# A change to a kernel

A Trainium2 kernel in raw Bass for eight cores. Each change is traced through the code before it is run; then its result is given, and at the end why.

## The inputs

From the reference program:

~~~python
D_MODEL = 1024
BATCH = 8
SEQ = 8192
DEPTH = 1
HEAD_DIM = 64
N_Q_HEADS = 8
N_KV_HEADS = 2
GQA_GROUP = N_Q_HEADS // N_KV_HEADS
D_ATTN = N_Q_HEADS * HEAD_DIM
D_KV = N_KV_HEADS * HEAD_DIM
D_CONV = D_MODEL - D_ATTN
D_MIX = D_ATTN + D_CONV
D_IN = D_ATTN + 2 * D_KV + 3 * D_CONV
WINDOW = 128
BLOCK = 128
CONV_WIDTH = 3
D_FF = 2816
ROPE_THETA = 10000.0
EPS = 1e-6
N_MOD = 6
def setup_inputs(seed: int = 0) -> dict:
    key = jax.random.key(seed)
    ks = jax.random.split(key, 20)
    f32 = jnp.float32
    nrm = lambda k, shape, scale: (jax.random.normal(k, shape, f32) * scale)
    gain = lambda k, shape: 1.0 + 0.05 * jax.random.normal(k, shape, f32)
    L = DEPTH
    return {
        "x": jax.random.normal(ks[0], (BATCH, SEQ, D_MODEL), f32),
        "c": jax.random.normal(ks[1], (BATCH, D_MODEL), f32),
        "positions": jnp.arange(SEQ, dtype=jnp.int32)[None, :]
                     + jax.random.randint(ks[2], (BATCH, 1), 0, 4096, dtype=jnp.int32),
        "ada_w": nrm(ks[3], (L, D_MODEL, N_MOD * D_MODEL), 0.5 * D_MODEL ** -0.5),
        "ada_b": nrm(ks[4], (L, N_MOD * D_MODEL), 0.02),
        "norm1_g": gain(ks[5], (L, D_MODEL)),
        "w_in": nrm(ks[6], (L, D_MODEL, D_IN), D_MODEL ** -0.5),
        "b_in": nrm(ks[7], (L, D_IN), 0.02),
        "conv_w": nrm(ks[8], (L, CONV_WIDTH, D_CONV), CONV_WIDTH ** -0.5),
        "attn_sinks": nrm(ks[9], (L, N_Q_HEADS), 0.5),
        "out_norm_attn_g": gain(ks[10], (L, D_ATTN)),
        "out_norm_conv_g": gain(ks[11], (L, D_CONV)),
        "w_o": nrm(ks[12], (L, D_MIX, D_MODEL), D_MIX ** -0.5),
        "norm2_g": gain(ks[13], (L, D_MODEL)),
        "w_up": nrm(ks[14], (L, D_MODEL, 2 * D_FF), D_MODEL ** -0.5),
        "ffn_conv_w": nrm(ks[15], (L, CONV_WIDTH, D_FF), CONV_WIDTH ** -0.5),
        "ffn_conv_b": nrm(ks[16], (L, D_FF), 0.02),
        "w_down": nrm(ks[17], (L, D_FF, D_MODEL), D_FF ** -0.5),
        "final_norm_g": gain(ks[18], (D_MODEL,)),
    }
~~~

## The kernel

This version passes the check below. Parts that the changes do not touch are left out, as marked.

~~~python
import math
from contextlib import ExitStack
import numpy as np
import concourse.bass as bass
import concourse.mybir as mybir
from concourse.bass_utils import run_bass_kernel_spmd
F32 = mybir.dt.float32
BF16 = mybir.dt.bfloat16
I32 = mybir.dt.int32
AF = mybir.ActivationFunctionType
ALU = mybir.AluOpType
D = 1024
DFF = 2816
NJ = DFF // 128
T = 512
EPS = 1e-6
C1 = 6.28125
C2 = 2 * math.pi - 6.28125
NWI = 2
NWU = 4
# ... lines 21 to 26 stand in the diff
def staged(n, names, cost):
    for t in range(n + len(names) - 1):
        for s in range(len(names) - 1, -1, -1):
# ... lines 30 to 35 stand in the diff
    yield "rope_b", 0
    yield None, 2.0
    yield "trig", 0
# ... lines 39 to 41 left out
    yield "rstd1", 0
    yield None, 2.0
# ... lines 44 to 57 stand in the diff
    yield "rstd2", 0
    yield None, 2.0
# ... lines 60 to 70 stand in the diff
            yield "ldx", t - 1
        if 1 <= t < NJ + 1:
            yield "val", t - 1
            yield "conv", t - 1
        if 2 <= t < NJ + 2:
            yield "silu", t - 2
# ... lines 77 to 82 stand in the diff
            yield "dn_ev", ph * 4 + tt
            if tt % 2 == 1:
# ... lines 85 to 124 left out
def psum_uses(order):
    count = [0] * 8
    uses = {}
# ... lines 128 to 134 stand in the diff
    ring = [5, 6, 4]
    for n, c, i in order:
        if n == "tr1":
            use((n, c, i), 4 + i)
        elif n == "win":
# ... lines 140 to 150 left out
        elif n in ("atr", "wo"):
# ... lines 152 to 162 left out
def build_nc(S):
    NCH = S // T
    nc = bass.Bass("TRN2", target_bir_lowering=False)
    order = schedule(NCH)
    uses = psum_uses(order)
    def din(name, shape, dt=F32):
        return nc.dram_tensor(name, shape, dt, kind="ExternalInput").ap()
    x_d = din("x", [S, D])
    pos_d = din("pos", [1, S], I32)
    ccol_d = din("ccol", [128, 8])
    adaw_d = din("ada_w", [D, 6 * D])
# ... lines 174 to 177 left out
    winl_d = din("w_in_l", [9, 128, 8 * 256])
# ... lines 179 to 183 left out
    wo_d = din("w_o", [D, D])
    wupl_d = din("w_up_l", [NJ, 128, 8 * 256])
    fcw_d = din("fcw", [128, NJ * 3])
    fcb_d = din("fcb", [128, NJ])
    wdn_d = din("w_down", [DFF, D])
    gfin_d = din("gfin", [1, D])
# ... lines 190 to 194 left out
    ws_bf = nc.dram_tensor("ws_bf", [9 + NJ, 128, 8 * 256], BF16, kind="Internal").ap()
    wdn_bf = nc.dram_tensor("wdn_bf", [DFF, D], BF16, kind="Internal").ap()
    with ExitStack() as stack:
        def sb(name, shape, dt=F32):
            return stack.enter_context(nc.sbuf_tensor("sb_" + name, shape, dt))
        def sem(name):
            return stack.enter_context(nc.semaphore(name))
        ps = [stack.enter_context(nc.psum_tensor(f"ps{i}", [128, 512], F32)) for i in range(8)]
        psb = [p[:].bitcast(BF16) for p in ps]
        xin = [sb(f"xin{i}", [128, 4, D]) for i in range(2)]
        hTm = sb("hTm", [128, 8, T], BF16)
# ... lines 206 to 212 stand in the diff
        kz = [[sb(f"kz{s}{g}", [128, T], BF16) for g in range(2)] for s in range(2)]
        posi = sb("posi", [128, T], I32)
        cosT = sb("cosT", [128, T])
        sinT = sb("sinT", [128, T])
# ... lines 217 to 229 stand in the diff
        ysq = [sb(f"ysq{i}", [128, T], BF16) for i in range(4)]
        ang, kf, rr, absr = xs_sb[0], xs_sb[1], cbuf[0], cbuf[1]
        yT = sb("yT", [128, 8, T], BF16)
        a1b = [sb(f"a1b{i}", [128, T]) for i in range(NA1)]
        fT = sb("fT", [128, NJ, T], BF16)
# ... lines 235 to 244 left out
        junk_m = cbuf[1][:].bitcast(BF16)
        junk_f = a1b[1][:].bitcast(BF16)
# ... lines 247 to 253 stand in the diff
        n2g = sb("n2g", [128, 8])
        a1c = sb("a1c", [128, 8])
# ... lines 256 to 266 stand in the diff
        sinks_b = sb("sinks_b", [128, 8])
        esink = sb("esink", [128, 8])
        gcat = sb("gcat", [128, 8])
        fcw = sb("fcw", [128, NJ * 3])
# ... lines 271 to 293 stand in the diff
        d_pos = sem("d_pos")
        d_wi = [sem(f"d_wsi{i}") for i in range(NWI)]
        d_wu = [sem(f"d_wsu{i}") for i in range(NWU)]
# ... lines 297 to 306 stand in the diff
        s_sqa = sem("act_sq_attn")
        s_sq3 = sem("act_sq_final")
# ... lines 309 to 321 left out
        v_seq = sem("dve_seq")
# ... lines 323 to 325 left out
        def freed(key):
            b, n = uses[key]
            return ps_free[b], n + 1
# ... lines 329 to 334 stand in the diff
            def start_use(key):
                b, n = uses[key]
                if n > 0:
# ... lines 338 to 364 stand in the diff
                    for kc in (2 * i, 2 * i + 1):
                        for tt in range(4):
                            col = (kc % 2) * T + tt * 128
                            ins = e.transpose(pb[:, col:col + 128], xn[tt][:, kc * 128:(kc + 1) * 128], ident_b[:])
                    ins.then_inc(full, 1)
# ... lines 370 to 377 stand in the diff
                    for kc in range(8):
                        if i < 17:
                            ins = e.matmul(p[:, :], lhsT=buf[:, kc, (i % 2) * 128:(i % 2 + 1) * 128], rhs=hTm[:, kc, :],
                                           start=kc == 0, stop=kc == 7)
                        else:
                            tt = i - 17
                            ins = e.matmul(p[:, 0:128], lhsT=hTm[:, kc, tt * 128:(tt + 1) * 128], rhs=buf[:, kc, 128:256],
# ... lines 385 to 398 left out
                elif n == "sc":
                    if i == 0:
                        e.wait_ge(s_qk, 5 * (c + 1))
                    for k, (g, kb) in enumerate(score_tiles(c, i)):
# ... lines 403 to 406 left out
                        p, _, full = start_use((n, c, i * 4 + k))
# ... lines 408 to 414 stand in the diff
                        e.wait_ge(*freed(("win", c, 20)))
                    for k in range(len(tiles)):
                        e.wait_ge(*freed(("sc", c, i * 4 + k)))
                    for g in range(2):
                        p, _, full = start_use((n, c, i * 2 + g))
# ... lines 420 to 429 left out
                elif n == "atr":
                    e.wait_ge(s_ynb, 4 * c + i + 1)
                    _, pb, full = start_use((n, c, i))
                    for j in range(4):
                        ins = e.transpose(pb[:, j * 128:(j + 1) * 128], ynb[i % 2][:, j * 128:(j + 1) * 128], ident_b[:])
                    ins.then_inc(full, 1)
                elif n == "wo":
                    tt, h = divmod(i, 2)
# ... lines 438 to 444 stand in the diff
                        ins = e.matmul(p[:, :], lhsT=yT[:, kc, tt * 128:(tt + 1) * 128], rhs=Wo_sb[:, kc, h * 512:(h + 1) * 512],
                                       start=kc == 0, stop=kc == 7)
# ... lines 447 to 454 stand in the diff
                    off = 0 if n == "gate" else 128
                    p, _, full = start_use((n, c, i))
                    for kc in range(8):
                        ins = e.matmul(p[:, :], lhsT=wsu[k % NWU][:, kc, off:off + 128], rhs=hTf[:, kc, :],
                                       start=kc == 0, stop=kc == 7)
                    ins.then_inc(full, 1)
                elif n == "dn":
                    ph, j0 = divmod(i, NJ)
                    j1 = min(j0 + DNB, NJ)
                    for tt in range(4):
                        if j0 == 0:
                            start_use(("dn", c, ph * 4 + tt))
                        for j in range(j0, j1):
                            k = (c * 2 + ph) * NJ + j
                            if tt == 0:
# ... lines 470 to 476 stand in the diff
                            elif tt == 3:
                                ins.then_inc(s_wd, 1)
# ... lines 479 to 490 stand in the diff
                    e.activation(out=sinT[:], in_=rr[:], func=AF.Sin)
# ... lines 492 to 494 left out
                    e.activation(out=cosT[:], in_=absr[:], func=AF.Sin, bias=halfpi[:, 0:1], scale=-1.0).then_inc(s_trig, 1)
# ... lines 496 to 517 left out
                elif n == "sq3":
                    for tt in range(4):
                        e.wait_ge(*freed(("dn", c, tt)))
                        e.wait_ge(*freed(("dn", c, 4 + tt)))
                        if tt == 0:
                            e.wait_ge(*freed(("val", c, NJ - 1)))
                        else:
                            e.wait_ge(s_sq3, 4 * c + tt)
                        e.activation(out=junk_f, in_=xin[slot][:, tt, :], func=AF.Square, scale=1.0 / 32,
                                     accum_out=stt_[:, 8 + tt:9 + tt]).then_inc(s_sq3, 1)
# ... lines 528 to 534 stand in the diff
                    for kc in (2 * i, 2 * i + 1):
                        ins = e.activation(out=hT[:, kc, :], in_=psb[b][:, (kc % 2) * T:(kc % 2 + 1) * T],
                                           func=AF.Identity, bias=sh[:, kc:kc + 1], scale=ac[:, kc:kc + 1])
                    ins.then_inc(ps_free[b], 1)
                elif n == "win_ev" and i < 17:
                    key = ("win", c, i)
                    b, _ = uses[key]
# ... lines 542 to 581 left out
                elif n == "conv":
# ... lines 583 to 593 left out
                    e.activation(out=gcar[:, i, :], in_=ps[b][:, T - 2:T], func=AF.Copy).then_inc(s_car, 1)
                elif n == "silu":
                    k = c * NJ + i
                    e.wait_ge(*freed(("gate", c, i)))
                    if c > 0:
                        e.wait_ge(s_fix, k - NJ + 1)
                    e.activation(out=a1b[k % NA1][:], in_=a1b[k % NA1][:], func=AF.Silu).then_inc(s_silu, 1)
# ... lines 601 to 612 stand in the diff
            e.memset(expo[:, 0:4], -0.5)
# ... lines 614 to 618 left out
                    e.memset(kz[s][g][:], 0.0)
# ... lines 620 to 660 stand in the diff
                    e.tensor_copy(out=kf[:], in_=posi[:]).then_inc(v_seq, 1)
# ... lines 662 to 671 stand in the diff
                elif n == "rope_b":
                    e.wait_ge(v_seq, nv)
                    e.scalar_tensor_tensor(out=rr[:], in0=kf[:], scalar=-C1, in1=ang[:], op0=ALU.mult, op1=ALU.add).then_inc(v_seq, 1)
                    e.wait_ge(v_seq, nv + 1)
                    e.scalar_tensor_tensor(out=rr[:], in0=kf[:], scalar=-C2, in1=rr[:], op0=ALU.mult, op1=ALU.add).then_inc(v_seq, 1)
                    e.wait_ge(v_seq, nv + 2)
# ... lines 678 to 787 left out
                elif n == "conv":
# ... lines 789 to 792 left out
                    e.scalar_tensor_tensor(out=a1[:, 1:T], in0=ps[b][:, 0:T - 1], scalar=fcw[:, i * 3 + 1:i * 3 + 2],
                                           in1=a1[:, 1:T], op0=ALU.mult, op1=ALU.add).then_inc(v_seq, 1)
                    nv += 1
                    e.wait_ge(v_seq, nv)
                    e.scalar_tensor_tensor(out=a1[:, 2:T], in0=ps[b][:, 0:T - 2], scalar=fcw[:, i * 3:i * 3 + 1],
                                           in1=a1[:, 2:T], op0=ALU.mult, op1=ALU.add).then_inc(ps_free[b], 1)
                elif n == "mul":
                    k = c * NJ + i
# ... lines 801 to 809 stand in the diff
                    e.wait_ge(*filled(("dn", c, i)))
                    xc = xin[slot][:, tt, ph * 512:(ph + 1) * 512]
# ... lines 812 to 817 stand in the diff
        @block.gpsimd
        def _(e):
            np_ = 0
            def add_eps(cols, src, np_):
# ... lines 822 to 862 stand in the diff
                    k = c * NJ + i
                    if c > 0:
                        e.wait_ge(*freed(("gate", c, i)))
                        e.tensor_tensor(out=a1b[k % NA1][:, 0:2], in0=a1b[k % NA1][:, 0:2], in1=gfix[:, i, :],
                                        op=ALU.add).then_inc(s_fix, 1)
# ... lines 868 to 912 left out
        def _(e):
            def small(dst, src):
                e.dma_start(out=dst, in_=src).then_inc(d_small, 16)
# ... lines 916 to 919 left out
            small(bcol[:], bcol_d[:, :])
            small(bv_b[:], bv_d[0:1, :].partition_broadcast(128))
            small(cw[:], cw_d[:, :])
            small(sinks_b[:], sinks_d[0:1, :].partition_broadcast(128))
# ... lines 924 to 982 stand in the diff
                    issued["wi"] = max(issued["wi"], upto)
                elif n == "ldx" and 0 < c < NCH - 1:
                    e.wait_ge(d_out[(c + 1) % 2][i], 16 * ((c + 1) // 2))
                    t0 = (c + 1) * T + i * 256
                    e.dma_start(out=xin[(c + 1) % 2][:, i * 2:i * 2 + 2, :],
                                in_=x_d[t0:t0 + 256, :].rearrange("(t p) d -> p t d", p=128)).then_inc(d_x[(c + 1) % 2][i], 16)
                elif n == "val":
                    upto = min(c * NJ + i + NWU + 1, NJ * NCH)
                    for k in range(issued["wu"], upto):
# ... lines 992 to 998 stand in the diff
    return nc
# ... lines 1000 to 1042 left out
    gate = w_up[:, :DFF].reshape(8, 128, NJ, 128)
    val = w_up[:, DFF:].reshape(8, 128, NJ, 128)
# ... lines 1045 to 1088 left out
def kernel(x, c, positions, ada_w, ada_b, norm1_g, w_in, b_in, conv_w, attn_sinks, out_norm_attn_g, out_norm_conv_g,
           w_o, norm2_g, w_up, ffn_conv_w, ffn_conv_b, w_down, final_norm_g):
    x = np.asarray(x)
    B, S, _ = x.shape
    shared = _prep_shared(ada_w, ada_b, norm1_g, w_in, b_in, conv_w, attn_sinks, out_norm_attn_g, out_norm_conv_g, w_o,
                          norm2_g, w_up, ffn_conv_w, ffn_conv_b, w_down, final_norm_g)
    out, _ = run(x, np.asarray(c), np.asarray(positions), shared, B, S)
    return out.astype(np.float32)
~~~

## The check

Each version is built for the chip and then run in the instruction-level simulator with its race detector on. The run must end, and the outputs must be finite and agree with the reference within bounds. A version can fail by a data race, a semaphore race, a deadlock, NaN or inf, wrong values, a read of memory that it has not written, or a refusal by the build. The simulator fills memory that was never written with NaN and refuses most reads of bytes that still belong to an earlier tile. The race detector takes semaphore waits and drains, with what follows from them, as order. Queue order serves between TensorE's matmuls and transposes, except in the row-tile case below; on another engine it does not order a compute instruction's write after an earlier compute instruction's read, whatever the distance. It also counts as data races, when nothing orders them, two engines on one PSUM bank and 32-partition quadrant, reads included; two matmuls from different row tiles of one tiling mode into one bank and quadrant; and two Pool instructions in which different Q7 cores both read or both write the same 16 partitions, the cores being counted from each operand's start partition. A wait on an engine's compute instruction covers its earlier compute instructions. Most reads of SBUF or PSUM bytes last written under another tensor's name are refused, padding included.

## Change 1, to the kernel above

~~~diff
--- before.py
+++ after.py
@@ -21,6 +21,7 @@
 NA1 = 3
 NWD = 8
 DNB = 4
+NSG = 4
 A_KIND = ["q", "q", "q", "q", "k"] + ["xs", "gb", "gc"] * 4
 DELTA = 0.10
 MSPAN = 0.84
@@ -30,6 +31,19 @@
             if 0 <= t - s < n:
                 yield names[s], t - s
         yield None, cost
+def weight_units():
+    yield from (("ada", v, kc) for v in (0, 1) for kc in range(8))
+    yield from (("win", p, h) for p in range(9) for h in range(2))
+    yield from (("ada", 2, kc) for kc in range(8))
+    yield from (("wo", kc, 0) for kc in range(8))
+    yield from (("ada", v, kc) for v in (3, 4, 5) for kc in range(8))
+    yield from (("wup", j, h) for j in range(NJ) for h in range(2))
+    yield from (("wdn", j, 0) for j in range(NJ))
+UNITS = list(weight_units())
+def pieces(kind, i):
+    for u, (k, p, _) in enumerate(UNITS):
+        if k == kind and p == i:
+            yield "st", u
 def mixer_order(c):
     yield "rope_a", 0
     yield None, 2.0
@@ -44,14 +58,35 @@
     for i in range(4):
         yield "xn1", i
         yield None, 1.2
+    if c == 0:
+        for v in range(2):
+            yield from pieces("ada", v)
+            yield "ada", v
+        yield "mod", 0
     yield from staged(4, ["tr1", "ev1"], 2.2)
-    yield from staged(21, ["win", "win_ev"], 2.2)
+    if c == 0:
+        yield from pieces("win", 0)
+    for t in range(22):
+        if t >= 1:
+            yield "win_ev", t - 1
+        if t < 21:
+            yield "win", t
+        if c == 0 and t % 2 == 0 and t < 16:
+            yield from pieces("win", t // 2 + 1)
+        yield None, 2.2
     yield from staged(5, ["rope_mm", "rope_ev"], 1.8)
     yield "css", 0
     yield None, 1.2
     yield "rcs", 0
     yield None, 1.2
-    yield from staged(4, ["sc", "pv", "anorm", "ayn", "atr", "aev"], 2.2)
+    if c == 0:
+        yield from pieces("ada", 2)
+        yield "ada", 2
+        yield "gev", 0
+    for k, st in enumerate(staged(4, ["sc", "pv", "anorm", "ayn", "atr", "aev"], 2.2)):
+        yield st
+        if c == 0 and k % 4 == 3 and k < 32:
+            yield from pieces("wo", k // 4)
     yield from staged(8, ["wo", "wo_ev"], 2.2)
     yield "sq2", 0
     yield None, 2.0
@@ -60,11 +95,29 @@
     for i in range(4):
         yield "xn2", i
         yield None, 1.2
-    yield from staged(4, ["tr2", "ev2"], 2.2)
+    if c == 0:
+        for i in range(4):
+            yield "tr2", i
+        for v in (3, 4):
+            yield from pieces("ada", v)
+            yield "ada", v
+        yield "mod", 1
+        for i in range(4):
+            yield "ev2", i
+        yield from pieces("ada", 5)
+        yield "ada", 5
+        yield "gev", 1
+    else:
+        yield from staged(4, ["tr2", "ev2"], 2.2)
 def ffn_order(c):
+    if c == 0:
+        yield from pieces("wup", 0)
+        yield from pieces("wup", 1)
     for t in range(NJ + 3):
         if t >= 3:
             yield "mul", t - 3
+        if c == 0 and t + 2 < NJ:
+            yield from pieces("wup", t + 2)
         if t < NJ:
             yield "gate", t
         if t in (1, 2):
@@ -77,6 +130,9 @@
         yield None, 3.6 if 0 < t < NJ else 1.8 if t <= NJ else 0.5
     for ph in range(2):
         for j in range(0, NJ, DNB):
+            if c == 0 and ph == 0:
+                for jw in range(j + 2 if j else 0, min(j + DNB + 2, NJ)):
+                    yield from pieces("wdn", jw)
             yield "dn", ph * NJ + j
             yield None, 1.1 * min(DNB, NJ - j)
         for tt in range(4):
@@ -128,7 +184,8 @@
     def use(key, bank):
         uses[key] = (bank, count[bank])
         count[bank] += 1
-    use(("modc", 0, 0), 0)
+    for w in range(2):
+        use(("modc", 0, w), 0)
     for gi in range(2):
         for h in range(2):
             use(("g", gi, h), 1 + h)
@@ -206,7 +263,10 @@
         hTf = sb("hTf", [128, 8, T], BF16)
         wsi = [sb(f"wsi{i}", [128, 8, 256], BF16) for i in range(NWI)]
         wsu = [sb(f"wsu{i}", [128, 8, 256], BF16) for i in range(NWU)]
-        wdn = [sb(f"wdn{i}", [128, 512], BF16) for i in range(NWD)]
+        wdn_all = sb("wdn", [128, NWD, 512], BF16)
+        wdn = [wdn_all[:, i, :] for i in range(NWD)]
+        stg = [sb(f"stg{i}", [128, D]) for i in range(NSG)]
+        wd_ob = [sb(f"wd_ob{i}", [128, D], BF16) for i in range(2)]
         Wo_sb = sb("Wo_sb", [128, 8, D], BF16)
         qkraw = sb("qkraw", [128, 5, T], BF16)
         qr = sb("qr", [128, 4, T], BF16)
@@ -217,13 +277,13 @@
         t1 = sb("t1", [128, T])
         t2 = sb("t2", [128, T])
         Vaug = [sb(f"Vaug{s}", [128, 4, 2, 65], BF16) for s in range(2)]
-        maskb = [sb(f"maskb{i}", [128, T], BF16) for i in range(2)]
+        maskb = [sb(f"maskb{i}", [128, 128], BF16) for i in range(2)]
         pT_all = sb("pT", [128, 8, T], BF16)
         pT = [pT_all[:, i, :] for i in range(8)]
         xn = [pT_all[:, 2 * i:2 * i + 2, :].rearrange("p a t -> p (a t)") for i in range(4)]
         yat = t1
         ynb = [sb(f"ynb{i}", [128, 512], BF16) for i in range(2)]
-        xs_sb = [sb(f"xs_sb{i}", [128, T]) for i in range(2)]
+        xs_sb = [t1, t2]
         ub = [sb(f"ub{i}", [128, T + 2]) for i in range(2)]
         ucar = sb("ucar", [128, 4, 2])
         cbuf = [sb(f"cbuf{i}", [128, T]) for i in range(2)]
@@ -247,7 +307,7 @@
         ccol = sb("ccol", [128, 8])
         ca = sb("ca", [128, 8])
         ca_bf = sb("ca_bf", [128, 8], BF16)
-        ca_rep = qr[:].rearrange("p a t -> p (a t)")[:, 0:1024].rearrange("p (k m) -> p k m", k=8)
+        ca_rep = wdn_all[:, 0:2, :].rearrange("p a t -> p (a t)").rearrange("p (k m) -> p k m", k=8)
         adabc = sb("adabc", [128, 32])
         modc = sb("modc", [128, 32])
         n1g = sb("n1g", [128, 8])
@@ -256,11 +316,6 @@
         a2c = sb("a2c", [128, 8])
         sh1 = modc[:, 0:8]
         sh2 = modc[:, 16:24]
-        fT32 = fT[:].rearrange("p j t -> p (j t)").bitcast(F32)
-        g_b = [fT32[:, 0:1024], fT32[:, 1024:2048]]
-        wd_stg = [fT32[:, 2048:3072], fT32[:, 3072:4096]]
-        wd_ob = [fT32[:, 4096:4608].bitcast(BF16), fT32[:, 4608:5120].bitcast(BF16)]
-        wo_stg = yT[:].rearrange("p k t -> p (k t)").bitcast(F32).rearrange("p (k n) -> p k n", k=2)
         bcol = sb("bcol", [128, 17])
         bv_b = sb("bv_b", [128, 128])
         cw = sb("cw", [128, 12])
@@ -271,23 +326,24 @@
         fcb = sb("fcb", [128, NJ])
         fcw3 = fcw[:].rearrange("p (j w) -> p j w", w=3)
         gfin_b = sb("gfin_b", [128, D])
+        g_b = [hTf[:].rearrange("p k t -> p (k t)").bitcast(F32)[:, 0:D], gfin_b[:]]
         cst_f = a1b[0]
         ident_b = sb("ident_b", [128, 128], BF16)
         rperm_b = sb("rperm_b", [128, 128], BF16)
         inv512 = sb("inv512", [128, 1], BF16)
         invf = sb("invf", [128, 1])
         halfpi = sb("halfpi", [128, 1])
-        adasb = [xin[i][:].rearrange("p a b -> p (a b)").bitcast(BF16).rearrange("p (k n) -> p k n", k=8)
-                 for i in range(2)]
+        ada_x = xin[1][:].rearrange("p a b -> p (a b)").bitcast(BF16).rearrange("p (k n) -> p k n", k=8)
+        ada_f = fT[:].rearrange("p j t -> p (j t)")[:, 0:8 * D].rearrange("p (k n) -> p k n", k=8)
+        adasb = [ada_x, Wo_sb[:], ada_f, ada_x, ada_f, ada_x]
         ps_full = [sem(f"ps{b}_full") for b in range(8)]
         ps_free = [sem(f"ps{b}_free") for b in range(8)]
         d_small = sem("d_small")
-        d_cwi = [sem(f"d_cast_win{i}") for i in range(3)]
-        d_cwu = [sem(f"d_cast_wup{i}") for i in range(6)]
-        d_ada = [sem(f"d_ada{i}") for i in range(2)]
-        d_wo = sem("d_wo")
-        d_wds = [sem(f"d_wdown_in{i}") for i in range(2)]
+        d_stg = [sem(f"d_stage{i}") for i in range(NSG)]
+        d_swi = [sem(f"d_win_out{i}") for i in range(NWI)]
+        d_swu = [sem(f"d_wup_out{i}") for i in range(NWU)]
         d_wdo = [sem(f"d_wdown_out{i}") for i in range(2)]
+        d_gfin = sem("d_gfin")
         d_x = [[sem(f"d_x{i}{h}") for h in range(2)] for i in range(2)]
         d_xf = [[sem(f"d_xfirst{i}{h}") for h in range(2)] for i in range(2)]
         d_out = [[sem(f"d_out{i}{h}") for h in range(2)] for i in range(2)]
@@ -297,10 +353,10 @@
         d_wd = [sem(f"d_wdn{i}") for i in range(NWD)]
         s_ca = sem("act_ca")
         s_const = sem("dve_const")
-        s_adaread = sem("pe_ada_read")
+        s_ada = sem("pe_ada_read")
+        s_castv = sem("dve_cast")
+        s_casta = sem("act_cast")
         s_mod = sem("dve_mod")
-        s_wo = sem("dve_wo")
-        s_wdm = sem("dve_wdown")
         s_rr = sem("dve_rr")
         s_trig = sem("act_trig")
         s_sq = sem("act_sq")
@@ -329,6 +385,47 @@
         def filled(key):
             b, n = uses[key]
             return ps_full[b], n + 1
+        def on_act(u):
+            return UNITS[u][0] in ("ada", "win", "wup") and u % 2 == 1
+        def cast(u):
+            return (s_casta if on_act(u) else s_castv), sum(on_act(x) == on_act(u) for x in range(u + 1))
+        unit_no = {x: u for u, x in enumerate(UNITS)}
+        def target(u):
+            kind, p, h = UNITS[u]
+            if kind == "ada":
+                return adasb[p][:, h, :]
+            if kind == "wo":
+                return Wo_sb[:, p, :]
+            if kind == "wdn":
+                return wd_ob[p % 2][:]
+            buf = wsi[p % NWI] if kind == "win" else wsu[p % NWU]
+            return buf[:, 4 * h:4 * h + 4, :].rearrange("p k n -> p (k n)")
+        def source(u):
+            kind, p, h = UNITS[u]
+            if kind == "ada":
+                return adaw_d[h * 128:(h + 1) * 128, p * D:(p + 1) * D]
+            if kind == "wo":
+                return wo_d[p * 128:(p + 1) * 128, :]
+            if kind == "wdn":
+                return wdn_d[p * 128:(p + 1) * 128, :]
+            return (winl_d if kind == "win" else wupl_d)[p, :, h * D:(h + 1) * D]
+        def wait_target(e, u):
+            kind, p, _ = UNITS[u]
+            e.wait_ge(d_stg[u % NSG], 16 * (u // NSG + 1))
+            if kind == "ada" and p >= 3:
+                e.wait_ge(s_ada, {3: 1, 4: 3, 5: 4}[p])
+            elif kind == "wo":
+                e.wait_ge(s_ada, 2)
+            elif kind == "win" and p >= NWI:
+                e.wait_ge(*filled(("win", 0, 2 * (p - NWI) + 1)))
+                e.wait_ge(d_swi[p % NWI], 16 * (p // NWI))
+            elif kind == "wup" and p >= NWU:
+                e.wait_ge(*filled(("val", 0, p - NWU)))
+                e.wait_ge(d_swu[p % NWU], 16 * (p // NWU))
+            elif kind == "wdn" and p >= 2:
+                e.wait_ge(d_wdo[p % 2], 16 * (p // 2))
+        def loads(k, first, n):
+            return sum(x % n == k % n for x in range(first, k + 1))
         block = stack.enter_context(nc.Block())
         @block.tensor
         def _(e):
@@ -338,27 +435,31 @@
                     e.wait_ge(ps_free[b], n)
                 return ps[b], psb[b], ps_full[b]
             e.wait_ge(s_const, 2)
-            colv = {0: 0, 1: 1, 3: 2, 4: 3}
-            for v in range(6):
-                s = v % 2
-                e.wait_ge(d_ada[s], 16 * (v // 2 + 1))
-                if v in colv:
-                    for oc in range(8):
-                        col = colv[v] * 8 + oc
-                        for kc in range(8):
-                            ins = e.matmul(ps[0][:, col:col + 1], lhsT=adasb[s][:, kc, oc * 128:(oc + 1) * 128],
-                                           rhs=ca_bf[:, kc:kc + 1], start=kc == 0, stop=kc == 7)
-                    ins.then_inc(s_adaread if v < 4 else ps_full[0], 1)
-                else:
-                    for h in range(2):
-                        p, _, full = start_use(("g", 0 if v == 2 else 1, h))
-                        for kc in range(8):
-                            ins = e.matmul(p[:, :], lhsT=ca_rep[:, kc, :], rhs=adasb[s][:, kc, h * 512:(h + 1) * 512],
-                                           start=kc == 0, stop=kc == 7)
-                        ins.then_inc(full, 1)
             for n, c, i in order:
                 sK = c % 2
-                if n in ("tr1", "tr2"):
+                if n == "ada":
+                    e.wait_ge(*cast(unit_no["ada", i, 6]))
+                    e.wait_ge(*cast(unit_no["ada", i, 7]))
+                    if i in (2, 5):
+                        for h in range(2):
+                            p, _, full = start_use(("g", i // 3, h))
+                            for kc in range(8):
+                                ins = e.matmul(p[:, :], lhsT=ca_rep[:, kc, :], rhs=adasb[i][:, kc, h * 512:(h + 1) * 512],
+                                               start=kc == 0, stop=kc == 7)
+                            if h == 0:
+                                ins.then_inc(full, 1)
+                        ins.then_inc(s_ada, 1)
+                    else:
+                        w = i // 3
+                        if i % 3 == 0:
+                            start_use(("modc", 0, w))
+                        for oc in range(8):
+                            col = (i % 3) * 8 + oc
+                            for kc in range(8):
+                                ins = e.matmul(ps[0][:, col:col + 1], lhsT=adasb[i][:, kc, oc * 128:(oc + 1) * 128],
+                                               rhs=ca_bf[:, kc:kc + 1], start=kc == 0, stop=kc == 7)
+                        ins.then_inc(s_ada, 1)
+                elif n in ("tr1", "tr2"):
                     if i == 0:
                         e.wait_ge(s_xn, 8 * c + (8 if n == "tr2" else 4))
                     _, pb, full = start_use((n, c, i))
@@ -370,8 +471,12 @@
                 elif n == "win":
                     k = c * 9 + min(i // 2, 8)
                     buf = wsi[k % NWI]
-                    if i % 2 == 0:
-                        e.wait_ge(d_wi[k % NWI], 16 * (k // NWI + 1))
+                    if i % 2 == 0 and i < 18:
+                        if c == 0:
+                            e.wait_ge(*cast(unit_no["win", k, 0]))
+                            e.wait_ge(*cast(unit_no["win", k, 1]))
+                        else:
+                            e.wait_ge(d_wi[k % NWI], 16 * loads(k, 9, NWI))
                     if i == 0:
                         e.wait_ge(*freed(("tr1", c, 3)))
                     p, _, full = start_use((n, c, i))
@@ -408,7 +513,7 @@
                         e.matmul(p[:, :], lhsT=kz[ksl][g][:, kcol * 128:(kcol + 1) * 128],
                                  rhs=qr[:, :, i * 128:(i + 1) * 128], start=True, stop=False)
                         mb = maskb[0] if kb == "cur" else maskb[1]
-                        e.matmul(p[:, :], lhsT=ident_b[:], rhs=mb[:], start=False, stop=True).then_inc(full, 1)
+                        e.matmul(p[:, :], lhsT=ident_b[:], rhs=mb[:].unsqueeze(1).broadcast_to([128, 4, 128]), start=False, stop=True).then_inc(full, 1)
                 elif n == "pv":
                     tiles = score_tiles(c, i)
                     if i == 0:
@@ -438,7 +543,7 @@
                     if i == 0:
                         e.wait_ge(*freed(("win", c, 16)))
                         if c == 0:
-                            e.wait_ge(s_wo, 4)
+                            e.wait_ge(*cast(unit_no["wo", 7, 0]))
                     e.wait_ge(*freed(("atr", c, tt)))
                     p, _, full = start_use((n, c, i))
                     for kc in range(8):
@@ -447,8 +552,11 @@
                     ins.then_inc(full, 1)
                 elif n in ("gate", "val"):
                     k = c * NJ + i
-                    if n == "gate":
-                        e.wait_ge(d_wu[k % NWU], 16 * (k // NWU + 1))
+                    if n == "gate" and c == 0:
+                        e.wait_ge(*cast(unit_no["wup", k, 0]))
+                        e.wait_ge(*cast(unit_no["wup", k, 1]))
+                    elif n == "gate":
+                        e.wait_ge(d_wu[k % NWU], 16 * loads(k, NJ, NWU))
                     if n == "gate" and i == 0:
                         for tt in range(4):
                             e.wait_ge(*freed(("tr2", c, tt)))
@@ -470,7 +578,7 @@
                                 e.wait_ge(d_wd[k % NWD], 16 * (k // NWD + 1))
                                 if ph == 0:
                                     e.wait_ge(*freed(("val", c, j)))
-                            ins = e.matmul(ps[tt][:, :], lhsT=fT[:, j, tt * 128:(tt + 1) * 128], rhs=wdn[k % NWD][:, :],
+                            ins = e.matmul(ps[tt][:, :], lhsT=fT[:, j, tt * 128:(tt + 1) * 128], rhs=wdn[k % NWD],
                                            start=j == 0, stop=j == NJ - 1)
                             if j == NJ - 1:
                                 ins.then_inc(ps_full[tt], 1)
@@ -479,12 +587,15 @@
         @block.scalar
         def _(e):
             na = 0
-            e.wait_ge(d_small, 18 * 16)
+            e.wait_ge(d_small, 17 * 16)
             e.activation(out=ca[:], in_=ccol[:], func=AF.Silu).then_inc(s_ca, 1)
             e.activation(out=esink[:], in_=sinks_b[:], func=AF.Exp).then_inc(s_ca, 1)
             for n, c, i in order:
                 slot = c % 2
-                if n == "trig":
+                if n == "st" and on_act(i):
+                    wait_target(e, i)
+                    e.activation(out=target(i), in_=stg[i % NSG][:], func=AF.Copy).then_inc(s_casta, 1)
+                elif n == "trig":
                     e.wait_ge(s_rr, c + 1)
                     if c == 0:
                         e.wait_ge(s_const, 2)
@@ -528,7 +639,7 @@
                 elif n in ("ev1", "ev2"):
                     hT, ac, sh = (hTm, a1c, sh1) if n == "ev1" else (hTf, a2c, sh2)
                     if c == 0 and i == 0:
-                        e.wait_ge(s_mod, 3)
+                        e.wait_ge(s_mod, 1 if n == "ev1" else 2)
                     key = ("tr1" if n == "ev1" else "tr2", c, i)
                     b, _ = uses[key]
                     e.wait_ge(*filled(key))
@@ -601,12 +712,11 @@
         @block.vector
         def _(e):
             nv = 0
-            e.wait_ge(d_small, 18 * 16)
+            e.wait_ge(d_small, 17 * 16)
             e.tensor_copy(out=ident_b[:], in_=cst_f[:, 0:128])
             e.tensor_copy(out=rperm_b[:], in_=cst_f[:, 128:256])
             for i_ in range(2):
-                e.tensor_scalar(out=maskb[i_][:].rearrange("p (h q) -> p h q", h=4),
-                                in0=cst_f[:, 256 + i_ * 128:256 + (i_ + 1) * 128].unsqueeze(1).broadcast_to([128, 4, 128]),
+                e.tensor_scalar(out=maskb[i_][:], in0=cst_f[:, 256 + i_ * 128:256 + (i_ + 1) * 128],
                                 scalar1=-1.0, scalar2=30000.0, op0=ALU.add, op1=ALU.mult)
             e.memset(inv512[:], 1.0 / 512)
             e.memset(halfpi[:], math.pi / 2)
@@ -620,41 +730,38 @@
             e.wait_ge(s_ca, 2)
             e.tensor_copy(out=ca_bf[:], in_=ca[:]).then_inc(s_const, 1)
             e.tensor_copy(out=ca_rep, in_=ca[:, :].unsqueeze(2).broadcast_to([128, 8, 128])).then_inc(s_const, 1)
-            for gi in range(2):
-                for h in range(2):
-                    b, _ = uses[("g", gi, h)]
-                    e.wait_ge(*filled(("g", gi, h)))
-                    e.tensor_tensor(out=g_b[gi][:, h * 512:(h + 1) * 512], in0=ps[b][:, :],
-                                    in1=g_b[gi][:, h * 512:(h + 1) * 512], op=ALU.add).then_inc(ps_free[b], 1)
-                if gi == 0:
-                    e.wait_ge(*filled(("modc", 0, 0)))
-                    e.tensor_tensor(out=modc[:], in0=ps[0][:, 0:32], in1=adabc[:], op=ALU.add).then_inc(ps_free[0], 1)
-                    e.wait_ge(*freed(("modc", 0, 0)))
-                    e.tensor_scalar(out=a1c[:], in0=modc[:, 8:16], scalar1=1.0, scalar2=None, op0=ALU.add)
-                    e.tensor_scalar(out=a2c[:], in0=modc[:, 24:32], scalar1=1.0, scalar2=None, op0=ALU.add).then_inc(s_mod, 1)
-                    e.wait_ge(s_mod, 1)
-                    e.tensor_tensor(out=a1c[:], in0=a1c[:], in1=n1g[:], op=ALU.mult).then_inc(s_mod, 1)
-                    e.tensor_tensor(out=a2c[:], in0=a2c[:], in1=n2g[:], op=ALU.mult).then_inc(s_mod, 1)
-            e.wait_ge(*freed(("g", 0, 0)))
-            e.wait_ge(*freed(("g", 0, 1)))
-            for q4 in range(4):
-                e.wait_ge(d_wo, 16 * (q4 + 1))
-                for k2 in range(2):
-                    kc = 2 * q4 + k2
-                    ins = e.scalar_tensor_tensor(out=Wo_sb[:, kc, :], in0=wo_stg[:, k2, :], scalar=gcat[:, kc:kc + 1],
-                                                 in1=g_b[0], op0=ALU.mult, op1=ALU.mult)
-                ins.then_inc(s_wo, 1)
-            e.wait_ge(*freed(("g", 1, 0)))
-            e.wait_ge(*freed(("g", 1, 1)))
-            for j in range(NJ):
-                s = j % 2
-                e.wait_ge(d_wds[s], 16 * (j // 2 + 1))
-                if j >= 2:
-                    e.wait_ge(d_wdo[s], 16 * (j // 2))
-                e.tensor_tensor(out=wd_ob[s], in0=wd_stg[s], in1=g_b[1], op=ALU.mult).then_inc(s_wdm, 1)
             for n, c, i in order:
                 slot = sK = c % 2
-                if n == "rope_a":
+                if n == "st" and not on_act(i):
+                    kind, p, _ = UNITS[i]
+                    wait_target(e, i)
+                    if kind == "wo":
+                        if p == 0:
+                            e.wait_ge(*freed(("g", 0, 1)))
+                        e.scalar_tensor_tensor(out=target(i), in0=stg[i % NSG][:], scalar=gcat[:, p:p + 1], in1=g_b[0],
+                                               op0=ALU.mult, op1=ALU.mult).then_inc(s_castv, 1)
+                    elif kind == "wdn":
+                        if p == 0:
+                            e.wait_ge(*freed(("g", 1, 1)))
+                        e.tensor_tensor(out=target(i), in0=stg[i % NSG][:], in1=g_b[1], op=ALU.mult).then_inc(s_castv, 1)
+                    else:
+                        e.tensor_copy(out=target(i), in_=stg[i % NSG][:]).then_inc(s_castv, 1)
+                elif n == "gev":
+                    e.wait_ge(s_ada, 3 if i == 0 else 6)
+                    for h in range(2):
+                        b, _ = uses[("g", i, h)]
+                        e.tensor_tensor(out=g_b[i][:, h * 512:(h + 1) * 512], in0=ps[b][:, :],
+                                        in1=g_b[i][:, h * 512:(h + 1) * 512], op=ALU.add).then_inc(ps_free[b], 1)
+                elif n == "mod":
+                    k = 16 * i
+                    ac, ng = ((a1c, n1g), (a2c, n2g))[i]
+                    e.wait_ge(s_ada, 2 if i == 0 else 5)
+                    e.tensor_tensor(out=modc[:, k:k + 16], in0=ps[0][:, 0:16], in1=adabc[:, k:k + 16],
+                                    op=ALU.add).then_inc(ps_free[0], 1)
+                    e.wait_ge(*freed(("modc", 0, i)))
+                    e.scalar_tensor_tensor(out=ac[:], in0=modc[:, k + 8:k + 16], scalar=1.0, in1=ng[:],
+                                           op0=ALU.add, op1=ALU.mult).then_inc(s_mod, 1)
+                elif n == "rope_a":
                     e.wait_ge(d_pos, 16 * (c + 1))
                     if c > 0:
                         e.wait_ge(*freed(("wo", c - 1, 7)))
@@ -662,10 +769,10 @@
                     e.wait_ge(v_seq, nv + 1)
                     e.tensor_scalar(out=ang[:], in0=kf[:], scalar1=invf[:, 0:1], scalar2=None, op0=ALU.mult).then_inc(v_seq, 1)
                     e.wait_ge(v_seq, nv + 2)
-                    e.tensor_scalar(out=t1[:], in0=ang[:], scalar1=1.0 / (2 * math.pi), scalar2=None,
+                    e.tensor_scalar(out=cosT[:], in0=ang[:], scalar1=1.0 / (2 * math.pi), scalar2=None,
                                     op0=ALU.mult).then_inc(v_seq, 1)
                     e.wait_ge(v_seq, nv + 3)
-                    e.tensor_copy(out=posi[:], in_=t1[:]).then_inc(v_seq, 1)
+                    e.tensor_copy(out=posi[:], in_=cosT[:]).then_inc(v_seq, 1)
                     e.wait_ge(v_seq, nv + 4)
                     e.tensor_copy(out=kf[:], in_=posi[:]).then_inc(v_seq, 1)
                     nv += 5
@@ -801,9 +908,6 @@
                     b, _ = uses[("val", c, i)]
                     e.wait_ge(s_silu, k + 1)
                     e.wait_ge(*filled(("val", c, i)))
-                    if c == 0 and i == 0:
-                        for s in range(2):
-                            e.wait_ge(d_wdo[s], 16 * (NJ // 2))
                     e.tensor_tensor(out=fT[:, i, :], in0=a1b[k % NA1][:], in1=ps[b][:, :], op=ALU.mult).then_inc(ps_free[b], 1)
                 elif n == "dn_ev":
                     ph, tt = divmod(i, 4)
@@ -812,6 +916,8 @@
                     e.tensor_tensor(out=xc, in0=xc, in1=ps[tt][:, :], op=ALU.add).then_inc(ps_free[tt], 1)
                 elif n == "fin":
                     e.wait_ge(s_rstd[2], c + 1)
+                    if c == 0 and i == 0:
+                        e.wait_ge(d_gfin, 16)
                     for tt in (i * 2, i * 2 + 1):
                         e.scalar_tensor_tensor(out=xin[slot][:, tt, :], in0=xin[slot][:, tt, :], scalar=rs_y[:, 8 + tt:9 + tt],
                                                in1=gfin_b[:], op0=ALU.mult, op1=ALU.mult).then_inc(s_fin, 1)
@@ -822,41 +928,26 @@
                 e.tensor_scalar(out=rs_v[:, cols], in0=src, scalar1=EPS, scalar2=None, op0=ALU.add).then_inc(p_seq, 1)
                 e.wait_ge(p_seq, np_ + 1)
                 return np_ + 1
-            def load_x(c, half):
-                t0 = c * T + half * 256
-                e.dma_start(out=xin[c % 2][:, half * 2:half * 2 + 2, :],
-                            in_=x_d[t0:t0 + 256, :].rearrange("(t p) d -> p t d", p=128)).then_inc(d_xf[c % 2][half], 16)
             def load_pos(c):
                 e.dma_start(out=posi[:], in_=pos_d[0:1, c * T:(c + 1) * T].partition_broadcast(128)).then_inc(d_pos, 16)
-            def ada_piece(v):
-                e.dma_start(out=adasb[v % 2], in_=adaw_d[:, v * D:(v + 1) * D].rearrange("(k p) n -> p k n", p=128)
-                            ).then_inc(d_ada[v % 2], 16)
-            for i in range(3):
-                e.dma_start(out=ws_bf[3 * i:3 * i + 3], in_=winl_d[3 * i:3 * i + 3]).then_inc(d_cwi[i], 16)
-            ada_piece(0)
-            ada_piece(1)
-            e.wait_ge(s_adaread, 1)
-            ada_piece(2)
-            e.wait_ge(s_adaread, 2)
-            ada_piece(3)
-            e.wait_ge(*filled(("g", 0, 1)))
-            ada_piece(4)
-            e.wait_ge(s_adaread, 3)
-            ada_piece(5)
-            for i in range(6):
-                j0, j1 = 4 * i, min(NJ, 4 * i + 4)
-                e.dma_start(out=ws_bf[9 + j0:9 + j1], in_=wupl_d[j0:j1]).then_inc(d_cwu[i], 16)
-            e.wait_ge(*filled(("modc", 0, 0)))
-            for half in range(2):
-                load_x(0, half)
             load_pos(0)
-            if NCH > 1:
-                e.wait_ge(*filled(("g", 1, 1)))
-                for half in range(2):
-                    load_x(1, half)
             e.wait_ge(s_const, 2)
             for n, c, i in order:
-                if n == "trig" and c + 1 < NCH:
+                if n == "st" and UNITS[i][0] in ("win", "wup", "wdn"):
+                    kind, p, h = UNITS[i]
+                    if kind == "wdn":
+                        e.wait_ge(*cast(i))
+                        e.dma_start(out=wdn_bf[p * 128:(p + 1) * 128, :], in_=wd_ob[p % 2][:]).then_inc(d_wdo[p % 2], 16)
+                    elif h == 1:
+                        e.wait_ge(*cast(i - 1))
+                        e.wait_ge(*cast(i))
+                        if kind == "win":
+                            e.dma_start(out=ws_bf[p].rearrange("p (k n) -> p k n", k=8), in_=wsi[p % NWI][:]
+                                        ).then_inc(d_swi[p % NWI], 16)
+                        else:
+                            e.dma_start(out=ws_bf[9 + p].rearrange("p (k n) -> p k n", k=8), in_=wsu[p % NWU][:]
+                                        ).then_inc(d_swu[p % NWU], 16)
+                elif n == "trig" and c + 1 < NCH:
                     e.wait_ge(s_rr, c + 1)
                     load_pos(c + 1)
                 elif n == "conv":
@@ -924,59 +1015,69 @@
             small(gcat[:], gcat_d[:, :])
             small(fcw[:], fcw_d[:, :])
             small(fcb[:], fcb_d[:, :])
-            small(gfin_b[:], gfin_d[0:1, :].partition_broadcast(128))
             small(cst_f[:, 0:128], ident_d[:, :])
             small(cst_f[:, 128:256], rperm_d[:, :])
             small(cst_f[:, 256:512], masks_d[:, :])
             small(invf[:], invf_d[:, :])
             small(g_b[0], adabg_d[0:1, :].partition_broadcast(128))
             small(g_b[1], adabg_d[1:2, :].partition_broadcast(128))
-            for q4 in range(4):
-                if q4 > 0:
-                    e.wait_ge(s_wo, q4)
-                e.dma_start(out=wo_stg, in_=wo_d[q4 * 256:(q4 + 1) * 256, :].rearrange("(k p) n -> p k n", p=128)
-                            ).then_inc(d_wo, 16)
-            for j in range(NJ):
-                s = j % 2
-                if j >= 2:
-                    e.wait_ge(s_wdm, j - 1)
-                e.dma_start(out=wd_stg[s], in_=wdn_d[j * 128:(j + 1) * 128, :]).then_inc(d_wds[s], 16)
-                if j >= 1:
-                    e.wait_ge(s_wdm, j)
-                    e.dma_start(out=wdn_bf[(j - 1) * 128:j * 128, :], in_=wd_ob[1 - s]).then_inc(d_wdo[1 - s], 16)
-            e.wait_ge(s_wdm, NJ)
-            e.dma_start(out=wdn_bf[(NJ - 1) * 128:NJ * 128, :], in_=wd_ob[(NJ - 1) % 2]).then_inc(d_wdo[(NJ - 1) % 2], 16)
+            def load_x(c, half):
+                t0 = c * T + half * 256
+                e.dma_start(out=xin[c][:, half * 2:half * 2 + 2, :],
+                            in_=x_d[t0:t0 + 256, :].rearrange("(t p) d -> p t d", p=128)).then_inc(d_xf[c][half], 16)
+            def load_stage(u):
+                e.dma_start(out=stg[u % NSG][:], in_=source(u)).then_inc(d_stg[u % NSG], 16)
+            for half in range(2):
+                load_x(0, half)
+            for u in range(NSG):
+                load_stage(u)
             def load_wi(k):
                 c, p = divmod(k, 9)
-                if c == 0:
-                    e.wait_ge(d_cwi[p // 3], 16)
-                if k >= NWI:
-                    c0, p0 = divmod(k - NWI, 9)
-                    e.wait_ge(*filled(("win", c0, 20 if p0 == 8 else 2 * p0 + 1)))
+                if c == 1:
+                    e.wait_ge(d_swi[p % NWI], 16 * (p // NWI + 1))
+                c0, p0 = divmod(k - NWI, 9)
+                if c0 == 0:
+                    e.wait_ge(d_swi[p0 % NWI], 16 * (p0 // NWI + 1))
+                e.wait_ge(*filled(("win", c0, 20 if p0 == 8 else 2 * p0 + 1)))
                 e.dma_start(out=wsi[k % NWI][:], in_=ws_bf[p].rearrange("p (k n) -> p k n", k=8)).then_inc(d_wi[k % NWI], 16)
             def load_wu(k):
                 c, j = divmod(k, NJ)
-                if c == 0:
-                    e.wait_ge(d_cwu[j // 4], 16)
-                if k >= NWU:
-                    e.wait_ge(*filled(("val", *divmod(k - NWU, NJ))))
+                if c == 1:
+                    e.wait_ge(d_swu[j % NWU], 16 * (j // NWU + 1))
+                c0, j0 = divmod(k - NWU, NJ)
+                if c0 == 0:
+                    e.wait_ge(d_swu[j0 % NWU], 16 * (j0 // NWU + 1))
+                e.wait_ge(*filled(("val", c0, j0)))
                 e.dma_start(out=wsu[k % NWU][:], in_=ws_bf[9 + j].rearrange("p (k n) -> p k n", k=8)).then_inc(d_wu[k % NWU], 16)
             def load_wd(k):
                 cp, j = divmod(k, NJ)
                 c, ph = divmod(cp, 2)
+                if cp == 0:
+                    e.wait_ge(d_wdo[j % 2], 16 * (j // 2 + 1))
+                if k < 2:
+                    e.wait_ge(*freed(("g", 1, 1)))
                 if k >= NWD:
                     cp0, j0 = divmod(k - NWD, NJ)
                     if j0 < NJ - 1:
                         e.wait_ge(s_wd, cp0 * (NJ - 1) + j0 + 1)
                     else:
                         e.wait_ge(*filled(("dn", cp0 // 2, cp0 % 2 * 4 + 3)))
-                e.dma_start(out=wdn[k % NWD][:], in_=wdn_bf[j * 128:(j + 1) * 128, ph * 512:(ph + 1) * 512]
+                e.dma_start(out=wdn[k % NWD], in_=wdn_bf[j * 128:(j + 1) * 128, ph * 512:(ph + 1) * 512]
                             ).then_inc(d_wd[k % NWD], 16)
-            for s in range(2):
-                e.wait_ge(d_wdo[s], 16 * (NJ // 2))
-            issued = {"wi": 0, "wu": 0, "wd": 0}
+            issued = {"wi": 9, "wu": NJ, "wd": 0}
             for n, c, i in order:
-                if n == "win" and i % 2 == 0 and i < 17:
+                if n == "st":
+                    e.wait_ge(*cast(i))
+                    if i + NSG < len(UNITS):
+                        load_stage(i + NSG)
+                    else:
+                        if i == len(UNITS) - 1:
+                            e.dma_start(out=gfin_b[:], in_=gfin_d[0:1, :].partition_broadcast(128)).then_inc(d_gfin, 16)
+                elif n == "ada" and i == 5 and NCH > 1:
+                    e.wait_ge(s_ada, 6)
+                    for half in range(2):
+                        load_x(1, half)
+                elif n == "win" and i % 2 == 0 and i < 17:
                     upto = min(c * 9 + i // 2 + NWI, 9 * NCH)
                     for k in range(issued["wi"], upto):
                         load_wi(k)
@@ -992,7 +1093,7 @@
                         load_wu(k)
                     issued["wu"] = max(issued["wu"], upto)
                 elif n == "dn":
-                    upto = min(c * 2 * NJ + i + NWD, 2 * NJ * NCH)
+                    upto = min(c * 2 * NJ + i + (NWD if c or i >= NJ else DNB), 2 * NJ * NCH)
                     for k in range(issued["wd"], upto):
                         load_wd(k)
                     issued["wd"] = max(issued["wd"], upto)
~~~

### Trace

1. Hunks in order.
 - NSG=4, `weight_units`, `UNITS`, `pieces`: staging list, 16 ada + 18 win + 8 ada + 8 wo + 24 ada + 44 wup + 22 wdn = 140 units.
 - `mixer_order`, `ffn_order`: steps `st`, `ada`, `mod`, `gev` for c = 0; win loop written out.
 - `psum_uses`: `modc` used twice on bank 0.
 - Buffers: `wdn_all`, `stg`, `wd_ob` new; masks 128 wide; `xs_sb` onto t1/t2; `ca_rep` onto `wdn_all`; `g_b` onto hTf and `gfin_b`; `adasb` onto xin[1], Wo_sb, fT.
 - Semaphores: `d_stg`, `d_swi`, `d_swu`, `d_gfin`, `s_ada`, `s_castv`, `s_casta` replace the old set.
 - PE: ada matmuls moved into the order; new waits for win, wo, gate; mask broadcast.
 - ACT and DVE: casts, `mod`, `gev`; `rope_a` temporary moves to cosT; `fT` wait removed; `fin` waits `d_gfin`.
 - Pool: write-outs of the cast weights. SP: stage loads, x loads, reload waits.

2. Staging ring. SP loads units 0 to 3, then at each `st` waits `cast(i)` and loads i+4. Unit 4 reuses stg0 after the cast of unit 0; the caster waits `16 * (u // NSG + 1)`, which is 32 for unit 4. Unit 139 waits 16·35 on stg3, whose loads are 3, 7, …, 139: 35 of them. Only one load per stage semaphore is in flight. The `st` order of the schedule (ada 0, 1; win 0 to 8; ada 2; wo; ada 3, 4, 5; wup; wdn) equals the UNITS order. This holds.

3. Targets of ada. adasb 0, 3, 5 are xin[1]; 2 and 4 are fT; 1 is Wo_sb. Piece 3 waits `s_ada` 1, 4 waits 3, 5 waits 4, wo waits 2. PE issues ada 0, 1, 2, 3, 4, 5 with one `s_ada` increment each, so 1 means ada 0 was read, 3 ada 2, 4 ada 3, 2 ada 1. Closed. The fT slice needs 8·1024 = 8192 of 22·512 = 11264 elements. The later `mul` into fT comes on DVE after `mod` 1, which waits `s_ada` 5. SP loads xin[1] after `s_ada` 6.

4. `g_b[0]` over hTf: can `ev2` write hTf while wo casts still read it? `e.wait_ge(s_mod, 1 if n == "ev1" else 2)`: the second `s_mod` increment is on DVE after all eight wo casts, and a wait covers earlier instructions of that engine. Closed. `g_b[1]` over `gfin_b`: the gfin load follows `cast(139)`, the last reader. `d_small` falls from 18 to 17 transfers, matching the one removed `small`.

5. `ca_rep` over wdn slots 0 and 1: last readers are the ada 5 matmuls. `if k < 2: e.wait_ge(*freed(("g", 1, 1)))` stands before the reload; DVE frees that bank only after `s_ada` 6. Ordered.

6. Bank semaphores of the moved ada steps. Does each counted use get one `ps_full` increment? `filled` returns `ps_full[b], n + 1`, so every use recorded by `use` must raise `ps_full[b]` once. Recorded first, before the order loop:
 - bank 0: modc 0 (n=0), modc 1 (n=1), count 2;
 - bank 1: g(0,0) n=0, g(1,0) n=1, count 2;
 - bank 2: g(0,1) n=0, g(1,1) n=1, count 2.
 The new PE code: in the branch for 2 and 5, `if h == 0: ins.then_inc(full, 1)` and, after the loop, `ins.then_inc(s_ada, 1)`. Bank 1 receives 2 increments in all; bank 2 receives none. In the modc branch the only increment is `ins.then_inc(s_ada, 1)`; the tuple from `start_use(("modc", 0, w))` is discarded. Bank 0 receives none. The removed code gave `ps_full[0]` its one and each g its own through `ins.then_inc(full, 1)` inside the h loop.

7. Is the shortfall made up anywhere in the printed lines? The consumers `mod` and `gev` raise only `ps_free`: two on bank 0, two on bank 1, two on bank 2. `gev` and `mod` wait on `s_ada`, so they do not notice. No printed line raises `ps_full[0]` or `ps_full[2]` as compensation, and `filled` and `use` are unchanged.

8. Who waits on those banks? The down projection writes `ps[tt][:, :]` for tt 0 to 3 and ends with `ins.then_inc(ps_full[tt], 1)`. `dn_ev` does `e.wait_ge(*filled(("dn", c, i)))`, and frees `ps_free[tt]`, so key ("dn", 0, 0) lies on bank 0. Suppose m other uses of bank 0 precede it, each raising full once. Then n = 2 + m and the wait asks for 3 + m; at that moment the increments made are m + 1. Two are missing. Any later use of bank 0 would have to start to supply them, but `start_use` for it waits `ps_free[0]` to reach its own n, which counts the `dn_ev` that is stuck. DVE halts there, so PE halts too. Bank 2 behaves the same with tt = 2.

9. Can the block come earlier? Use modc 1 is numbered n = 1 but executed after tr2. Any bank 0 use between modc 0 and ada 3 has n of at least 2 and waits `ps_free[0]` ≥ 2, whereas only `mod` 0 has raised it to 1; the second comes from `mod` 1, which needs ada 3 and 4 further on in the same PE stream. The same holds for banks 1 and 2 before ada 2. The bank choice of win and the scores is in lines left out, so this earlier stop is possible only. Step 8 does not depend on it.

10. Remaining places, briefly. The mask matmul's rhs broadcast `[128, 4, 128]` is a free-dimension step of 0 with dim 0 the partitions, and gives 512 columns, one bank. `rope_a` writing cosT: for c = 0 nobody used it; for c > 0 `freed(("wo", c - 1, 7))` comes first, after the previous chunk's rotary work. `xs_sb` as t1/t2: the readers of xs and the writes in `rope_ev` are in lines left out, so the order of those cannot be judged. Wdn casts at j=0 cover 0 to 5 and SP asks for 4 tiles; at j=4 casts 6 to 9 and 8 tiles; enough. The wup cast of p ≥ 4 waits `filled(("val", 0, p - 4))` and the write-out, both earlier in order.

11. Weighing: the missing `ps_full` increments on banks 0 and 2 are certain on every schedule, since the counts are fixed by the code. A race around t1/t2 is only a possibility from unseen lines. The forecast is a hang: a consumer waiting on `ps_full[0]` or `ps_full[2]`, at the latest `dn_ev` of the first chunk, never proceeds.

Verdict before the run: it deadlocks (chance of passing: 4 in 100).

### Result

The version deadlocked.

~~~text
DeadlockException: Deadlock detected!
simulate(): machine quiescent with 5 timeline(s) still parked — deadlock:
  Core 0: DVE waits for ACT, ACT waits for PE, PE waits for DVE.
  Core 0: DVE is stuck at I-25508 (EventSemaphore, just before kernel.py:900): act_carry (Sem173) is 0 and must be >= 1. ACT I-20149 (Activation, kernel.py:705) would add 1, but comes 2 instructions after I-20147, where ACT is stuck; 351 more instructions would add to it.
  Core 0: ACT is stuck at I-20147 (EventSemaphore, just before kernel.py:701): ps0_full (Sem100) is 1 and must be >= 3. PE I-934 (Matmult, kernel.py:566) would add 1, but comes 8 instructions after I-926, where PE is stuck; 206 more instructions would add to it.
  Core 0: PE is stuck at I-926 (EventSemaphore, just before kernel.py:566): ps0_free (Sem108) is 2 and must be >= 3. DVE I-25511 (TensorScalarPtr, kernel.py:904) would add 1, but comes 3 instructions after I-25508, where DVE is stuck; 207 more instructions would add to it.
  Core 0: PL is stuck at I-31624 (EventSemaphore, just before kernel.py:948): dve_cast (Sem160) is 45 and must be >= 46. DVE I-25515 (TensorCopy, kernel.py:748) would add 1, but comes 7 instructions after I-25508, where DVE is stuck; 39 more instructions would add to it.
  Core 0: SP is stuck at I-33367 (EventSemaphore, just before kernel.py:1029): dve_cast (Sem160) is 45 and must be >= 46. DVE I-25515 (TensorCopy, kernel.py:748) would add 1, but comes 7 instructions after I-25508, where DVE is stuck; 39 more instructions would add to it.
~~~

## Trying a fix

Step 6 found this. ACT's message, ps0_full 1 against >= 3, lacks exactly the two modc increments; bank 2 lacks two from g. Each use needs one ps_full increment. The neighbouring matmul can supply it, leaving s_ada on the last, since mod and gev wait on s_ada.

~~~diff
--- before.py
+++ after.py
@@ -447,6 +447,6 @@
                                 ins = e.matmul(p[:, :], lhsT=ca_rep[:, kc, :], rhs=adasb[i][:, kc, h * 512:(h + 1) * 512],
                                                start=kc == 0, stop=kc == 7)
-                            if h == 0:
-                                ins.then_inc(full, 1)
+                                if kc == (7 if h == 0 else 6):
+                                    ins.then_inc(full, 1)
                         ins.then_inc(s_ada, 1)
                     else:
@@ -459,4 +459,6 @@
                                 ins = e.matmul(ps[0][:, col:col + 1], lhsT=adasb[i][:, kc, oc * 128:(oc + 1) * 128],
                                                rhs=ca_bf[:, kc:kc + 1], start=kc == 0, stop=kc == 7)
+                            if i % 3 == 1 and oc == 6:
+                                ins.then_inc(ps_full[0], 1)
                         ins.then_inc(s_ada, 1)
                 elif n in ("tr1", "tr2"):
~~~

Banks 0, 1 and 2 each gain two ps_full increments before the FFN, so every later filled count is exact. Two of them come one matmul or one column group before the use ends, but no printed consumer waits on those uses; s_ada still marks completion. The banks and buffers take no more space. The remaining risk is a fault in later chunks, such as t1 and t2 sharing, which the deadlock hid. Passing is likely. Chance of passing: 84 in 100.

The patched version passed the check.

The run confirms that the deadlock is gone; the patched version was not run on a chip. The patch cures the miscount and keeps the change whole. It gives up `ps_full` as a completion mark for both `modc` uses and for `g` with h = 1. It adds two increments on bank 0 and two on bank 2; bank 1 already had both. The forecast's "Two of them come" early is wrong: all four added increments do.

## Why change 1 failed

`filled` returns `ps_full[b], n + 1`, so every use booked in `psum_uses` must raise its bank's `ps_full` once; this rule comes from the code. The kernel before the change raised each count once. A chip would hang too (not run): these are real waits whose remaining increments all lie behind other stuck waits, a cause that the Trainium skill's page on debugging hangs names.

The trace in hindsight. The trace's forecast was right, and steps 6 and 7 decided it. One false point, in step 8: "DVE halts there" places the stop at `dn_ev`; the run stopped DVE earlier, in `conv`, on `act_carry`, behind ACT's wait on `ps0_full`, which has the same shortage of two. Step 11's "at the latest" covers this.

Step 9 left an earlier stop open because of left-out lines; `ps0_free` at 2 shows that both `mod` steps ran, so bank 0 did not block before them. Bank 2's shortage, also found in step 6, was not what stopped the failing run. Step 10 left `t1`/`t2` unjudged on unseen lines; the patched version leaves them alone and passed.

To carry over. When a change moves a PSUM group's completion onto another semaphore, recount the bank's `ps_full` increments against the uses still booked for it: later waits on the bank count those earlier uses even if their own consumers no longer do.
